# A change to a kernel

A Trainium2 kernel in Tile for eight cores. Each change is traced through the code before it is run; then its result is given, and at the end why.

## The inputs

From the reference program:

~~~python
D_MODEL = 2048
BATCH = 1
SEQ = 256
DEPTH = 1
HEAD_DIM = 128
N_HEADS = D_MODEL // HEAD_DIM
N_HEADS_SB = N_HEADS // 2
N_HEADS_DIL = N_HEADS - N_HEADS_SB
D_SB = N_HEADS_SB * HEAD_DIM
D_DIL = N_HEADS_DIL * HEAD_DIM
QKV_WIDTH = 3 * (D_SB + D_DIL)
DILATED_BRANCHES = ((128, 1), (512, 4), (2048, 16))
QUERY_BLOCK = 128
D_FF = 5504
CONV_WIDTH = 3
ROPE_THETA = 10000.0
RMS_EPS = 1e-6
kernel_name = 'hybrid_stickbreaking_dilated_convffn_layer'
_drawn_inputs = setup_float32
def setup_float32(seed: int = 0) -> dict:
    key = jax.random.key(0)
    ks = jax.random.split(key, 16)
    f32 = jnp.float32
    def gain(k, n):
        return 1.0 + 0.05 * jax.random.normal(k, (DEPTH, n), f32)
    return {
        'x': jax.random.normal(ks[0], (BATCH, SEQ, D_MODEL), f32),
        'pre_mix_gain': gain(ks[1], D_MODEL),
        'post_mix_gain': gain(ks[2], D_MODEL),
        'pre_ffn_gain': gain(ks[3], D_MODEL),
        'post_ffn_gain': gain(ks[4], D_MODEL),
        'w_in': jax.random.normal(ks[5], (DEPTH, D_MODEL, QKV_WIDTH), f32) * D_MODEL ** -0.5,
        'sb_out_gain': gain(ks[6], D_SB),
        'dil_out_gain': gain(ks[7], D_DIL),
        'w_out': jax.random.normal(ks[8], (DEPTH, D_SB + D_DIL, D_MODEL), f32) * (D_SB + D_DIL) ** -0.5,
        'w_up': jax.random.normal(ks[9], (DEPTH, D_MODEL, 2 * D_FF), f32) * D_MODEL ** -0.5,
        'conv_w': jax.random.normal(ks[10], (DEPTH, CONV_WIDTH, 2 * D_FF), f32) * CONV_WIDTH ** -0.5,
        'conv_b': 0.02 * jax.random.normal(ks[11], (DEPTH, 2 * D_FF), f32),
        'w_down': jax.random.normal(ks[12], (DEPTH, D_FF, D_MODEL), f32) * D_FF ** -0.5,
    }
def setup_float32(seed=0):
    import zlib
    import numpy as np
    out = dict(_drawn_inputs(seed))
    spreads = {}
    factors = {'conv_b': 3.435}
    for name, (base, spread) in spreads.items():
        noise = np.random.default_rng([zlib.crc32(name.encode()), seed]).standard_normal(out[name].shape)
        drawn = base * np.exp(spread * noise) if base else spread * noise
        out[name] = __import__('jax').numpy.asarray(drawn.astype(out[name].dtype))
    for name, factor in factors.items():
        out[name] = (out[name] * factor).astype(out[name].dtype)
    return out
def setup_inputs():
    return {k: jnp.asarray(v).astype(jnp.bfloat16) for k, v in setup_float32(0).items()}
~~~

## The kernel

This version passes the check below.

~~~python
import math
import numpy as np
import concourse.bass as bass
from concourse import mybir
BF = mybir.dt.bfloat16
F32 = mybir.dt.float32
I32 = mybir.dt.int32
ACT = mybir.ActivationFunctionType
ALU = mybir.AluOpType
AX = mybir.AxisListType
D = 2048
FF = 5504
FL = FF // 8
EPS = 1e-6
NEG = -1e30
CORES = ("core_a", "core_b", "hbm")
def input_shard_spec():
    return {
        "w_out": (None, None, CORES),
        "w_down": (None, None, CORES),
    }
def _bf16(a):
    import ml_dtypes
    return np.asarray(a, dtype=np.float32).astype(ml_dtypes.bfloat16)
def _constants():
    i = np.arange(128)
    kk, qq = i[:, None], i[None, :]
    def dil_count(d):
        ok = d >= 0
        return (ok & (d <= 128)).astype(int) + (ok & (d % 4 == 0)) + (ok & (d % 16 == 0))
    hi = np.zeros((2, 128, 2, 128), np.float32)
    lo = np.zeros((2, 128, 2, 128), np.float32)
    for b, d in enumerate([qq + 128 - kk, qq - kk]):
        hi[0, :, b] = np.where(d > 0, 0.0, NEG)
        c = dil_count(d)
        lg = np.where(c > 0, np.log(np.maximum(c, 1)), NEG).astype(np.float32)
        h = _bf16(lg).astype(np.float32)
        hi[1, :, b] = h
        lo[1, :, b] = np.where(c > 0, lg - h, 0.0)
    tri = np.where(kk >= qq, -1.0, 0.0)
    ones = np.ones((128, 1), np.float32)
    inv = 10000.0 ** (-np.arange(0, 128, 2, dtype=np.float32) / np.float32(128))
    ang = np.arange(256, dtype=np.float32)[None, :] * inv.astype(np.float32)[:, None]
    cos = np.concatenate([np.cos(ang), np.cos(ang)], 0)
    sin = np.concatenate([np.sin(ang), np.sin(ang)], 0)
    rot = np.zeros((128, 128), np.float32)
    for d in range(64):
        rot[d + 64, d] = -1.0
        rot[d, d + 64] = 1.0
    s = 128.0 ** -0.25
    per = []
    for t in range(2):
        sb, dl = float(t == 0), float(t == 1)
        per.append(np.concatenate([
            (cos if t else np.ones_like(cos)) * s, (sin if t else np.zeros_like(sin)) * s, rot, ones * sb, ones * dl,
            hi[t].reshape(128, 256), lo[t].reshape(128, 256), tri * sb,
        ], 1))
    per = np.stack([per[r // 4] for r in range(8)])
    return _bf16(per), _bf16(np.eye(128))
def kernel(tc, ins, outs):
    nc = tc.nc
    out = outs[0]
    per_np, eye_np = _constants()
    per_d = nc.inline_tensor(per_np, name="per_core_tables")
    eye_d = nc.inline_tensor(eye_np, name="eye_table")
    WP = per_np.shape[2]
    sp, dve, act, pe, pool = nc.sync, nc.vector, nc.scalar, nc.tensor, nc.gpsimd
    from contextlib import ExitStack
    with ExitStack() as st:
        sb = st.enter_context(tc.sbuf_pool(name="sb", bufs=1))
        ps = st.enter_context(tc.psum_pool(name="ps", bufs=1))
        def T(shape, dt, name, tag=None):
            return sb.tile(shape, dt, name=name, **({"tag": tag} if tag else {}))
        def PS(shape, dt, name, bank):
            return ps.tile(shape, dt, name=name, tag=f"bank{bank}")
        HV = range(2)
        og = [T([128, 2, 8, 128], BF, f"og{h}") for h in HV]
        mg = [T([128, 8, 256], BF, f"mg{h}") for h in HV]
        sg1 = [T([8, 128], F32, f"sga{h}") for h in HV]
        sg2 = [T([8, 256], F32, f"sgb{h}") for h in HV]
        yg = [[T([128, 8, 256], BF, f"yg{h}{p}") for p in range(3)] for h in HV]
        fg = [T([128, 8, 256], BF, f"fg{h}") for h in HV]
        tg = [T([128, 8, 2], F32, f"tg{h}") for h in HV]
        xg = [b[:].rearrange("p i r t -> p (i r t)").rearrange("p (r c) -> p r c", r=8) for b in og]
        shared_bufs = og + mg + sg1 + sg2 + yg[0] + yg[1] + fg + tg
        cc = st.enter_context(tc.collective(
            replica_groups=[list(range(8))], shared_outs=[b[:] for b in shared_bufs], sems=len(shared_bufs) + 6))
        sems = iter(cc.sems)
        def gather(dst, mine, rows=False):
            dst = dst[:]
            s = next(sems)
            inc = cc.remote_dma_broadcast_einops(dst, mine, remote_sem=s,
                                                 repeat="R p f -> S (R p) f" if rows else "R p f -> S p R f")
            trigger = cc.last_trigger
            cc.wait_inc(s, inc, acquire=[dst])
            return trigger
        eye = T([128, 128], BF, "eye")
        rowsA = T([40, 128], BF, "rowsA")
        act.dma_start(out=eye[:], in_=eye_d[:, :])
        act.dma_start(out=rowsA[0:16, :], in_=ins["pre_mix_gain"].rearrange("o (k p) -> (o k) p", p=128))
        act.dma_start(out=rowsA[16:32, :], in_=ins["pre_ffn_gain"].rearrange("o (k p) -> (o k) p", p=128))
        act.preload_act_table_set("natural_log_exp_and_others")
        x = ins["x"][0]
        xs = T([128, 2, 2048], BF, "xs", tag="xs")
        for c in range(4):
            sp.dma_start(out=xs[:, :, c * 512:(c + 1) * 512], in_=x.rearrange("(h p) c -> p h c", p=128)[:, :, c * 512:(c + 1) * 512])
        pid = sp.partition_id()
        c256 = pid * 256
        w_in = ins["w_in"][0].rearrange("(k p) c -> p k c", p=128)
        woff = (pid % 4) * 256 + (pid // 4) * 3072
        hoff = (pid % 4) * 256
        win = [T([128, 4, 3, 256], BF, f"win{k}", tag=f"w{k}") for k in range(4)]
        def load_win(kc, g):
            return sp.dma_start(out=win[kc][:, :, g, :], in_=w_in[:, kc * 4:kc * 4 + 4, bass.ds(woff + g * 1024, 256)])
        tab = T([128, WP], BF, "tab")
        per_r = per_d[bass.ds(pid, 1), :, :].rearrange("o p w -> (o p) w")
        for kc in range(4):
            for g in range(2):
                load_win(kc, g)
        sp.dma_start(out=tab[:, 0:642], in_=per_r[:, 0:642])
        load_win(0, 2)
        sp.dma_start(out=tab[:, 642:], in_=per_r[:, 642:])
        bulk = [load_win(kc, 2) for kc in range(1, 4)]
        for row, name, off in ((32, "post_mix_gain", c256), (34, "pre_ffn_gain", c256), (36, "sb_out_gain", hoff), (38, "dil_out_gain", hoff)):
            sp.dma_start(out=rowsA[row:row + 2, :], in_=ins[name][:, bass.ds(off, 256)].rearrange("o (k p) -> (o k) p", p=128))
        xo = T([128, 2, 256], BF, "xo")
        bulk.append(sp.dma_start(out=xo[:], in_=x.rearrange("(h p) c -> p h c", p=128)[:, :, bass.ds(c256, 256)]))
        def sync_after(i, j, why):
            tc.add_manual_dep(i.ins, j.ins.name, mybir.DependencyInfo(mybir.DependencyClass.Sync, mybir.DependencyReason.DATA), reason=why)
        def paced(depth=5, **kw):
            i = sp.dma_start(**kw)
            if len(bulk) >= depth:
                sync_after(i, bulk[-depth], "pace bulk loads")
            bulk.append(i)
            return i
        wo = T([128, 16, 256], BF, "wo", tag="xs")
        w_o = ins["w_out"][0].rearrange("(k p) c -> p k c", p=128)
        for i in range(4):
            paced(out=wo[:, i * 4:i * 4 + 4], in_=w_o[:, i * 4:i * 4 + 4])
        g3b = T([128, 256], BF, "g3b")
        sp.dma_start(out=g3b[:], in_=ins["post_ffn_gain"][:, bass.ds(c256, 256)].to_broadcast([128, 256]))
        rowsB = T([8, FL], BF, "rowsB")
        cw, cb = ins["conv_w"][0], ins["conv_b"]
        fo = pid * FL
        for g in range(2):
            o = fo + g * FF
            sp.dma_start(out=rowsB[g * 4:g * 4 + 3, :], in_=cw[:, bass.ds(o, FL)])
            sp.dma_start(out=rowsB[g * 4 + 3:g * 4 + 4, :], in_=cb[:, bass.ds(o, FL)])
        w_up = ins["w_up"][0].rearrange("(k p) c -> p k c", p=128)
        wuA = [T([128, 8, 752], BF, f"wuA{i}") for i in range(2)]
        wuB = [T([128, 8, 624], BF, f"wuB{i}") for i in range(2)]
        w_up_loads = []
        for grp in (((wuA, 0, 0, 0, 320), (wuB, 0, 1, 0, 256)), ((wuB, 256, 0, 320, 688),), ((wuA, 320, 1, 256, 688),)):
            for i in range(2):
                for dst, o, g, a, b in grp:
                    for k0 in range(0, 8, 2):
                        w_up_loads.append(paced(out=dst[i][:, k0:k0 + 2, o:o + b - a], in_=w_up[:, i * 8 + k0:i * 8 + k0 + 2, bass.ds(fo + g * FF + a, b - a)]))
        wdt = [T([128, 12, 256], BF, f"wd{i}", tag=f"w{i}") for i in range(4)]
        w_dn = ins["w_down"][0].rearrange("(r f) c -> f r c", r=8)
        tiles = [(0, 128), (128, 256), (320, 448), (448, 576), (576, 688), (256, 320)]
        for j in range(6):
            a, b = tiles[j]
            for r in range(0, 8, 4):
                i, e = divmod(j * 8 + r, 12)
                paced(depth=2, out=wdt[i][0:b - a, e:e + 4, :], in_=w_dn[a:b, r:r + 4])
        def wup(k, g, j):
            a, b = tiles[j]
            if j == 5:
                return wuA[k // 8][:, k % 8, 256:384]
            if g == 0:
                return wuA[k // 8][:, k % 8, a:b] if b <= 320 else wuB[k // 8][:, k % 8, a - 64:b - 64]
            return wuB[k // 8][:, k % 8, a:b] if b <= 256 else wuA[k // 8][:, k % 8, a + 64:b + 64]
        cosT, sinT, rotm, flags = tab[:, 0:256], tab[:, 256:512], tab[:, 512:640], tab[:, 640:642]
        m_hi, m_lo, tri = tab[:, 642:898], tab[:, 898:1154], tab[:, 1154:1282]
        E = mybir.EngineType
        st.enter_context(tc.manual_schedule(engines={E.PE, E.DVE, E.Activation, E.Pool}))
        warm = T([128, 512], BF, "warm")
        dve.memset(warm[:], 0.0)
        eyef = T([128, 128], F32, "eyef")
        ones256 = T([128, 256], BF, "ones256")
        pool.memset(ones256[:], 1.0)
        epsc = T([128, 1], F32, "epsc")
        pool.memset(epsc[:], EPS)
        onesm = T([128, 128], BF, "onesm")
        pool.memset(onesm[:], 1.0 / 128.0)
        ones8 = T([8, 128], F32, "ones8")
        pool.memset(ones8[:], 1.0)
        usA = [T([128, 2, 130], F32, f"usA{j}") for j in range(6)]
        for j in range(6):
            pool.memset(usA[j][:, :, 0:2], 0.0)
        ys = [[T([128, 2, 128], BF, f"ys{h}{p}") for p in range(3)] for h in HV]
        for h in HV:
            pool.memset(ys[h][2][:], 0.0)
        pool.tensor_copy(eyef[:], eye[:])
        def keep_warm(n, bank):
            w = PS([128, 512], F32, "wps", bank)
            for _ in range(n):
                pe.matmul(w[:], lhsT=warm[:, 0:128], rhs=warm[:], start=True, stop=True)
        keep_warm(7, 3)
        gA = T([128, 40], F32, "gA")
        hT = T([128, 16, 256], BF, "hT", tag="hT")
        x2T = T([128, 16, 256], BF, "x2T", tag="x2T")
        sxp = T([128, 2, 4], F32, "sxp")
        junk = T([128, 512], BF, "junk")
        qk = [PS([128, 4, 128], F32, f"qk{h}", h) for h in HV]
        ptx = []
        def x2_chunk(q):
            for kk in range(4):
                k = q * 4 + kk
                if q < 2:
                    act.activation(x2T[:, k, :], ptx[q][:, kk, :], ACT.Copy, scale=gA[:, 16 + k:17 + k])
                else:
                    dve.tensor_scalar(out=x2T[:, k, :], in0=ptx[q][:, kk, :], scalar1=gA[:, 16 + k:17 + k], scalar2=None, op0=ALU.mult)
        for q in range(4):
            ptx.append(PS([128, 4, 256], BF, f"ptx{q}", 4 + q))
            for h in HV:
                for kk in range(4):
                    k = q * 4 + kk
                    pe.transpose(ptx[q][:, kk, h * 128:(h + 1) * 128], xs[:, h, k * 128:(k + 1) * 128], eye[:])
            if q == 0:
                pt = PS([128, 32], BF, "ptA", 2)
                pe.transpose(pt[:], rowsA[0:32, :], eye[0:32, 0:32])
                dve.tensor_copy(gA[:, 0:32], pt[:])
            for h in HV:
                act.activation(junk[:], xs[:, h, q * 512:(q + 1) * 512], ACT.Square, accum_out=sxp[:, h, q:q + 1])
            for kk in range(4):
                k = q * 4 + kk
                dve.tensor_scalar(out=hT[:, k, :], in0=ptx[q][:, kk, :], scalar1=gA[:, k:k + 1], scalar2=None, op0=ALU.mult)
        x2_chunk(0)
        def qk_mm(h, ks):
            for k in ks:
                for n in range(4):
                    i, g = divmod(n, 2)
                    pe.matmul(qk[h][:, n, :], lhsT=win[k // 4][:, k % 4, g, i * 128:(i + 1) * 128], rhs=hT[:, k, h * 128:(h + 1) * 128],
                              start=(k == 0 and n == 0), stop=(k == 15 and n == 3))
        def v_mm(h, ks):
            for k in ks:
                pe.matmul(vp[h][:], lhsT=hT[:, k, h * 128:(h + 1) * 128], rhs=win[k // 4][:, k % 4, 2, :],
                          start=(k == 0), stop=(k == 15))
        sx = T([128, 2], F32, "sx")
        x2_chunk(2)
        dve.reduce_sum(out=sx[:], in_=sxp[:], axis=AX.X)
        def rsqrt_mean(dst, src, tmp):
            act.activation(tmp, src, ACT.Ln, scale=1.0 / D, bias=epsc[:])
            return act.activation(dst, tmp, ACT.Exp, scale=-0.5)
        sxb = T([128, 256], F32, "sxb")
        r0b = T([128, 256], BF, "r0b")
        cosr = T([128, 256], BF, "cosr")
        sinr = T([128, 256], BF, "sinr")
        f32t = T([128, 256], F32, "f32t")
        keep_warm(3, 3)
        qk_mm(0, range(0, 4))
        qk_mm(1, range(0, 2))
        qk_mm(0, range(4, 8))
        qk_mm(1, range(2, 4))
        qk_mm(0, range(8, 12))
        x2_chunk(1)
        spx = PS([128, 256], F32, "spx", 3)
        for h in HV:
            pe.matmul(spx[:, h * 128:(h + 1) * 128], lhsT=sx[:, h:h + 1].to_broadcast([128, 128]), rhs=eyef[:], start=True, stop=True)
        rsqrt_mean(r0b[:], spx[:], f32t[:])
        r0 = T([128, 2], F32, "r0")
        r0t = T([128, 2], F32, "r0t")
        qk_mm(0, range(12, 16))
        def each(name, shape, dt, tag=None):
            return [T(shape, dt, f"{name}{h}", tag=tag and f"{tag}{h}") for h in HV]
        q0, t1, t2 = each("q0_", [128, 4, 128], BF, "gl"), each("t1_", [128, 4, 128], BF, "ta"), each("t2_", [128, 4, 128], BF, "tb")
        qr = [T([128, 4, 128], BF, f"qr{h}") for h in HV]
        za, spl, P = ([T([128, 2, 1 + h, 128], dt, f"{n}{h}", tag=f"{n}{h}") for h in HV] for n, dt in (("za", F32), ("spl", BF), ("P", BF)))
        mx, dg, sq = each("mx", [128, 2], F32), each("dgm", [128, 2, 128], BF), each("sq", [128, 2, 2, 128], BF)
        d2, oT, vs = each("d2_", [128, 2, 128], F32), each("oT", [128, 2, 128], BF), each("vs", [128, 256], BF)
        TS = [slice(h * 128, (h + 1) * 128) for h in HV]
        isf = T([128, 2], F32, "isf")
        nall, ndil, dones, sones = (T([128, 128], BF, n) for n in ("nall", "ndil", "dones", "sones"))
        def bc(ap, n, at=1):
            shape = list(ap.shape)
            shape.insert(at, n)
            return ap.unsqueeze(at).to_broadcast(shape)
        def rope_a(h):
            act.activation(q0[h][:], qk[h][:], ACT.Copy)
            dve.tensor_tensor(out=t1[h][:], in0=q0[h][:], in1=bc(cosr[:, TS[h]], 4), op=ALU.mult)
        def rope_b(h, bank):
            rp = PS([128, 4, 128], F32, f"rp{h}", bank)
            pe.matmul(rp[:], lhsT=rotm, rhs=q0[h][:], start=True, stop=True)
            dve.tensor_tensor(out=t2[h][:], in0=rp[:], in1=bc(sinr[:, TS[h]], 4), op=ALU.mult)
            dve.tensor_tensor(out=qr[h][:], in0=t1[h][:], in1=t2[h][:], op=ALU.add)
        def scores(name, h, last, bank):
            t = PS([128, 2, 1 + h, 128], F32, f"{name}{h}", bank)
            a = 0 if h else 128
            for n, m in enumerate((m_hi, m_lo)):
                pe.matmul(t[:].rearrange("p i b q -> p i (b q)"), lhsT=eye[:], rhs=bc(m[:, a:256], 2), start=(n == 0), stop=False)
            for i in HV:
                for b in range(1 + h):
                    pe.matmul(t[:, i, b, :], lhsT=qr[b][:, 2 * i + 1, :], rhs=qr[h][:, 2 * i, :], start=False, stop=(last and i == 1 and b == h))
            return t
        def sp_a(h, z):
            dve.tensor_scalar(out=za[h][:].bitcast(I32), in0=z[:].bitcast(I32), scalar1=0x7fffffff, scalar2=None, op0=ALU.bitwise_and)
            act.activation(za[h][:], za[h][:], ACT.Exp, scale=-1.0)
            act.activation(za[h][:], za[h][:], ACT.Ln, bias=1.0)
        def sp_b(h, z):
            dve.scalar_tensor_tensor(out=spl[h][:], in0=z[:], scalar=0.0, in1=za[h][:], op0=ALU.max, op1=ALU.add)
        def row_max(h, bank):
            t = PS([128, 2, 128 * (1 + h)], F32, f"zq{h}", bank)
            for b in range(1 + h):
                m = m_hi[:, 0:128] if b < h else m_hi[:, 128:256]
                pe.matmul(t[:, :, b * 128:(b + 1) * 128], lhsT=m, rhs=bc(eye[:], 2), start=(b == 0), stop=False)
            for i in HV:
                for b in range(1 + h):
                    pe.matmul(t[:, i, b * 128:(b + 1) * 128], lhsT=qr[h][:, 2 * i, :], rhs=qr[b][:, 2 * i + 1, :], start=False, stop=(i == 1 and b == h))
            return t
        def max_dg(h, t):
            dve.reduce_max(out=mx[h][:], in_=t[:], axis=AX.X)
            for i in HV:
                dve.tensor_scalar(out=dg[h][:, i, :], in0=eye[:], scalar1=mx[h][:, i:i + 1], scalar2=None, op0=ALU.mult)
        def probs(h, z2):
            pe.matmul(z2[:], lhsT=ndil[:], rhs=bc(dg[h][:], 1 + h, 2), start=False, stop=False)
            if h:
                pe.matmul(z2[:, :, 0, :], lhsT=nall[:], rhs=spl[h][:, :, 1, :], start=False, stop=False)
            pe.matmul(z2[:], lhsT=tri, rhs=spl[h][:], start=False, stop=True)
            act.activation(P[h][:], z2[:], ACT.Exp)
        def heads_a(h, bank):
            n = PS([128, 2, 2, 128], F32, f"nd{h}", bank)
            for i in HV:
                for b in range(1 + h):
                    pe.matmul(n[:, 0, i, :], lhsT=vs[b][:, i * 128:(i + 1) * 128], rhs=P[h][:, i, b, :], start=(b == 0), stop=(b == h))
            pe.matmul(n[:, 1], lhsT=sones[:], rhs=ones256[:], start=True, stop=False)
            for b in range(1 + h):
                pe.matmul(n[:, 1], lhsT=dones[:], rhs=P[h][:, :, b, :], start=False, stop=(b == h))
            act.activation(sq[h][:, 0], n[:, 0], ACT.Square)
            act.activation(sq[h][:, 1], n[:, 1], ACT.Square, scale=math.sqrt(EPS))
            return n
        def heads_b(h, n, bank):
            ss = PS([128, 2, 128], F32, f"ss{h}", bank)
            for a in range(2):
                pe.matmul(ss[:], lhsT=onesm[:], rhs=sq[h][:, a], start=(a == 0), stop=(a == 1))
            act.activation(d2[h][:], ss[:], ACT.Ln)
            act.activation(d2[h][:], d2[h][:], ACT.Exp, scale=-0.5)
        def heads_c(h, n):
            for i in HV:
                dve.scalar_tensor_tensor(out=oT[h][:, i, :], in0=n[:, 0, i, :], scalar=hg[:, i:i + 1], in1=d2[h][:, i, :], op0=ALU.mult, op1=ALU.mult)
                gather(og[h][:, i], oT[h][:, i])
        x2_chunk(3)
        dve.tensor_tensor(out=cosr[:], in0=r0b[:], in1=cosT, op=ALU.mult)
        dve.tensor_tensor(out=sinr[:], in0=r0b[:], in1=sinT, op=ALU.mult)
        pool.tensor_copy(isf[:], flags)
        for t, src, col, m in ((nall, ones256, 0, -1.0), (ndil, ones256, 1, -1.0), (dones, ones256, 1, 1.0), (sones, onesm, 0, 1.0)):
            pool.tensor_scalar(out=t[:], in0=src[:, 0:128], scalar1=isf[:, col:col + 1], scalar2=m, op0=ALU.mult, op1=ALU.mult)
        rope_a(0)
        act.activation(sxb[:], spx[:], ACT.Copy)
        rsqrt_mean(r0[:], sx[:], r0t[:])
        qk_mm(1, range(4, 6))
        rope_b(0, 4)
        vp = [PS([128, 256], F32, "vp0", 2)]
        v_mm(0, range(0, 8))
        zA = scores("z", 0, True, 5)
        sp_a(0, zA)
        zqA = row_max(0, 6)
        max_dg(0, zqA)
        sp_b(0, zA)
        yA = scores("y", 0, False, 7)
        v_mm(0, range(8, 16))
        act.activation(vs[0][:], vp[0][:], ACT.Copy, scale=r0[:, 0:1])
        probs(0, yA)
        hg = T([128, 2], F32, "hg")
        gg = T([128, 2], F32, "gg")
        ptb = PS([128, 8], BF, "ptb", 3)
        pe.transpose(ptb[:], rowsA[32:40, :], eye[32:40, 32:40])
        dve.tensor_copy(gA[:, 32:40], ptb[:])
        dve.tensor_scalar(out=hg[:], in0=gA[:, 36:38], scalar1=isf[:, 0:1], scalar2=None, op0=ALU.mult)
        dve.scalar_tensor_tensor(out=hg[:], in0=gA[:, 38:40], scalar=isf[:, 1:2], in1=hg[:], op0=ALU.mult, op1=ALU.add)
        dve.tensor_tensor(out=gg[:], in0=gA[:, 32:34], in1=gA[:, 34:36], op=ALU.mult)
        qk_mm(1, range(6, 7))
        nA = heads_a(0, 0)
        qk_mm(1, range(7, 9))
        heads_b(0, nA, 4)
        heads_c(0, nA)
        qk_mm(1, range(9, 16))
        rope_a(1)
        vp.append(PS([128, 256], F32, "vp1", 3))
        v_mm(1, range(0, 8))
        rope_b(1, 5)
        xoT = T([128, 2, 256], BF, "xoT")
        def own_x(bank):
            pxo = PS([128, 2, 256], BF, "pxo", bank)
            for c in range(2):
                for h in HV:
                    pe.transpose(pxo[:, c, TS[h]], xo[:, h, c * 128:(c + 1) * 128], eye[:])
            act.activation(xoT[:], pxo[:], ACT.Copy)
        ms, sqm, mraw, m1 = (each(n, [128, 2, 128], BF) for n in ("ms", "sqm", "mraw", "m1"))
        prod = each("prod", [128, 2, 2, 128], BF)
        st1, st2r = each("st1", [1, 128], F32), each("st2r", [1, 256], F32)
        def out_proj(h, banks):
            mp = [PS([128, 128], F32, f"mp{h}{c}", banks[c]) for c in range(2)]
            for i in range(2):
                for c in range(2):
                    for r in range(8):
                        pe.matmul(mp[c][:], lhsT=wo[:, 2 * r + i, c * 128:(c + 1) * 128], rhs=og[h][:, i, r, :],
                                  start=(i == 0 and r == 0), stop=(i == 1 and r == 7))
            for c in range(2):
                act.activation(sqm[h][:, c], mp[c][:], ACT.Square)
                dve.tensor_scalar(out=ms[h][:, c], in0=mp[c][:], scalar1=gg[:, c:c + 1], scalar2=None, op0=ALU.mult)
            return mp
        def mix_send(h, mp, bank):
            s1 = PS([1, 128], F32, f"s1_{h}", bank)
            for c in range(2):
                pe.matmul(s1[:], lhsT=ones256[:, 0:1], rhs=sqm[h][:, c], start=(c == 0), stop=(c == 1))
            act.activation(st1[h][:], s1[:], ACT.Copy)
            gather(sg1[h], st1[h][:], rows=True)
            for c in range(2):
                act.activation(mraw[h][:, c], mp[c][:], ACT.Copy)
            return gather(mg[h], ms[h][:].rearrange("p c t -> p (c t)"))
        def cross_a0(h):
            for c in range(2):
                dve.tensor_scalar(out=m1[h][:, c], in0=mraw[h][:, c], scalar1=gA[:, 32 + c:33 + c], scalar2=None, op0=ALU.mult)
        def cross_a(h):
            dve.tensor_tensor(out=prod[h][:, :, 0], in0=m1[h][:], in1=xoT[:, :, TS[h]], op=ALU.mult)
            dve.tensor_tensor(out=prod[h][:, :, 1], in0=m1[h][:], in1=m1[h][:], op=ALU.mult)
        def cross_b(h, bank):
            s2 = PS([1, 256], F32, f"s2_{h}", bank)
            for c in range(2):
                pe.matmul(s2[:], lhsT=ones256[:, 0:1], rhs=prod[h][:, c], start=(c == 0), stop=(c == 1))
            dve.tensor_copy(st2r[h][:], s2[:])
            gather(sg2[h], st2r[h][:], rows=True)
        r1w = each("r1w", [128, 128], BF)
        r1f, tq, r2s = (each(n, [128, 128], F32) for n in ("r1f", "tq", "r2s"))
        r1t, r2t = (each(n, [128, 128], F32, "rt") for n in ("r1t", "r2t"))
        x1T = T([128, 2, 16, 128], BF, "x1T", tag="hT")
        def mix_norm(h, bank):
            p = PS([128, 128], F32, f"sm{h}", bank)
            pe.matmul(p[:], lhsT=ones8[:], rhs=sg1[h][:], start=True, stop=True)
            rsqrt_mean(r1w[h][:], p[:], r1t[h][:])
            act.activation(r1f[h][:], r1t[h][:], ACT.Exp, scale=-0.5)
        def x1_chunk(h, q):
            a, b = ((0, 2), (2, 6), (6, 10), (10, 16))[q]
            dst = x1T[:, h, a:b, :]
            dve.tensor_tensor(out=dst, in0=mg[h][:, a // 2:b // 2].rearrange("p r (c t) -> p (r c) t", c=2), in1=bc(r1w[h][:], b - a), op=ALU.mult)
            dve.tensor_tensor(out=dst, in0=dst, in1=x2T[:, a:b, TS[h]], op=ALU.add)
        def x1_norm(h, bank):
            p = PS([128, 2, 128], F32, f"sn{h}", bank)
            pe.matmul(p[:], lhsT=ones8[:], rhs=sg2[h][:], start=True, stop=True)
            t = tq[h][:]
            dve.tensor_tensor(out=t, in0=r1f[h][:], in1=p[:, 1], op=ALU.mult)
            dve.scalar_tensor_tensor(out=t, in0=p[:, 0], scalar=2.0, in1=t, op0=ALU.mult, op1=ALU.add)
            dve.tensor_tensor(out=t, in0=t, in1=r1f[h][:], op=ALU.mult)
            dve.tensor_tensor(out=t, in0=t, in1=sxb[:, TS[h]], op=ALU.add)
            return rsqrt_mean(r2s[h][:], t, r2t[h][:])
        x1o = [T([128, 256], BF, f"x1o{h}") for h in HV]
        def residual_a(h):
            pool.tensor_tensor(out=m1[h][:], in0=m1[h][:], in1=bc(r1w[h][:], 2), op=ALU.mult)
        def residual_b(h, bank):
            mn = PS([128, 256], F32, f"mn{h}", bank)
            pe.matmul(mn[:], lhsT=eye[:], rhs=xo[:, h, :], start=True, stop=False)
            for c in range(2):
                pe.matmul(mn[:, TS[c]], lhsT=m1[h][:, c], rhs=eye[:], start=False, stop=(c == 1))
            act.activation(x1o[h][:], mn[:], ACT.Copy)
            gather(xg[h], x1o[h][:])
        gB = T([128, 48], F32, "gB")
        def conv_params(bank):
            ptc = PS([128, 7, 8], BF, "ptc", bank)
            for j, (a, b) in enumerate(tiles[:5] + [(256, 384), (192, 320)]):
                pe.transpose(ptc[0:b - a, j, :], rowsB[:, a:b], eye[0:8, 0:8])
            return ptc
        def conv_params_copy(ptc):
            dve.tensor_copy(gB[:, 0:32], ptc[:, 0:4, :].rearrange("p j s -> p (j s)"))
            dve.tensor_copy(gB[0:112, 32:40], ptc[0:112, 4, :])
            dve.tensor_copy(gB[0:64, 40:44], ptc[0:64, 5, 0:4])
            dve.tensor_copy(gB[64:128, 40:44], ptc[64:128, 6, 4:8])
        class Tile:
            def __init__(self, j, h, bank, acc):
                self.j, self.h, self.bank, self.tag = j, h, bank, acc
                self.n = tiles[j][1] - tiles[j][0] if j < 5 else 128
                self.G = 1 if j == 5 else 2
                self.u = None
            def mm(self, ks=range(16), gs=(0, 1)):
                if self.u is None:
                    self.u = PS([128, 2, 128], F32, f"u{self.j}{self.h}", self.bank)
                    self.first = True
                for k in ks:
                    for g in gs[:self.G]:
                        pe.matmul(self.u[0:self.n, g, :], lhsT=wup(k, g, self.j), rhs=x1T[:, self.h, k, :],
                                  start=self.first, stop=(k == 15 and g == self.G - 1))
                        self.first = False
            def conv_a(self):
                n, G, j, h = self.n, self.G, self.j, self.h
                self.us = us = usA[j] if h == 0 else T([128, 2, 130], F32, f"usB{j}", tag=("za1", "spl1")[j % 2])
                if h:
                    pool.tensor_copy(us[0:n, 0:G, 0:2], usA[j][0:n, 0:G, 128:130])
                dve.tensor_tensor(out=us[0:n, 0:G, 2:130], in0=self.u[0:n, 0:G, :], in1=bc(r2s[h][0:n, :], G), op=ALU.mult)
                self.acc = T([128, 2, 128], F32, f"acc{j}{h}", tag=self.tag)
                for g in range(G):
                    col = j * 8 + g * 4
                    act.activation(self.acc[0:n, g], us[0:n, g, 2:130], ACT.Identity, scale=gB[0:n, col + 2:col + 3], bias=gB[0:n, col + 3:col + 4])
            def tap(self, g, tap):
                n, col = self.n, self.j * 8 + g * 4 + tap
                dve.scalar_tensor_tensor(out=self.acc[0:n, g], in0=self.us[0:n, g, tap:tap + 128], scalar=gB[0:n, col:col + 1], in1=self.acc[0:n, g], op0=ALU.mult, op1=ALU.add)
            def conv_b(self, split=False):
                n = self.n
                split = split and self.G == 2
                if split:
                    t = T([128, 128], F32, f"tap{self.j}{self.h}", tag=("za0", "P1")[self.j % 2])
                    col = self.j * 8 + 4
                    act.activation(t[0:n], self.us[0:n, 1, 0:128], ACT.Copy, scale=gB[0:n, col:col + 1])
                for g in range(self.G):
                    self.tap(g, 1)
                    if g == 0 or not split:
                        self.tap(g, 0)
                if split:
                    pool.tensor_tensor(out=self.acc[0:n, 1], in0=self.acc[0:n, 1], in1=t[0:n], op=ALU.add)
            def gelu(self):
                self.gl = T([128, 128], F32, f"gel{self.j}{self.h}", tag=f"gl{self.j % 2}")
                if self.j < 5:
                    return act.activation(self.gl[0:self.n], self.acc[0:self.n, 0], ACT.Gelu_apprx_tanh)
                return act.activation(self.gl[64:128], self.acc[0:64, 0], ACT.Gelu_apprx_tanh)
            def send(self):
                j, n, y = self.j, self.n, ys[self.h][self.j // 2]
                if j < 5:
                    pool.tensor_tensor(out=y[0:n, j % 2], in0=self.gl[0:n], in1=self.acc[0:n, 1], op=ALU.mult)
                else:
                    pool.tensor_tensor(out=y[0:64, 1], in0=self.gl[64:128], in1=self.acc[64:128, 0], op=ALU.mult)
                if j % 2:
                    gather(yg[self.h][j // 2], y[:].rearrange("p a t -> p (a t)"))
        def down(h, f, cols, j):
            n = tiles[j][1] - tiles[j][0]
            for r in range(8):
                pe.matmul(f, lhsT=yg[h][j // 2][0:n, r, TS[j % 2]], rhs=wdt[(j * 8 + r) // 12][0:n, (j * 8 + r) % 12, cols],
                          start=(j == 0 and r == 0), stop=(j == 5 and r == 7))
        mp = out_proj(0, (0, 2))
        mgA = mix_send(0, mp, 6)
        sync_after(w_up_loads[15], mgA, "keep the queue short for the mix exchange")
        v_mm(1, range(8, 16))
        zB = scores("z", 1, True, 7)
        act.activation(vs[1][:], vp[1][:], ACT.Copy, scale=r0[:, 1:2])
        sp_a(1, zB)
        cross_a0(0)
        zqB = row_max(1, 4)
        own_x(5)
        cross_a(0)
        max_dg(1, zqB)
        sp_b(1, zB)
        yB = scores("y", 1, False, 6)
        mix_norm(0, 3)
        ptc = conv_params(4)
        conv_params_copy(ptc)
        probs(1, yB)
        cross_b(0, 5)
        x1_chunk(0, 0)
        x1_chunk(0, 1)
        TAGS = ("ta0", "tb0", "ta1", "tb1")
        A = [Tile(j, 0, (0, 2, 4, 5, 6, 0)[j], TAGS[(0, 1, 2, 3, 0, 1)[j]]) for j in range(6)]
        B = [Tile(j, 1, (1, 3, 2, 4, 5, 6)[j], TAGS[(2, 3, 0, 1, 2, 3)[j]]) for j in range(6)]
        for q, ks in enumerate((range(0, 2), range(2, 6), range(6, 10), range(10, 16))):
            A[0].mm(ks)
            A[1].mm(ks)
            if q == 0:
                nB = heads_a(1, 1)
                x1_chunk(0, 2)
                x1_chunk(0, 3)
            if q == 1:
                heads_b(1, nB, 3)
                heads_c(1, nB)
            if q == 2:
                x1_norm(0, 4)
        A[0].conv_a()
        A[1].conv_a()
        A[2].mm(gs=(0,))
        A[3].mm(gs=(0,))
        A[0].conv_b()
        A[1].conv_b()
        mp = out_proj(1, (1, 3))
        A[4].mm(range(8), gs=(0,))
        mix_send(1, mp, 7)
        cross_a0(1)
        cross_a(1)
        A[4].mm(range(8, 16), gs=(0,))
        cross_b(1, 7)
        A[2].mm(gs=(1,))
        mix_norm(1, 7)
        A[2].conv_a()
        A[3].mm(range(8), gs=(1,))
        x1_chunk(1, 0)
        x1_chunk(1, 1)
        A[3].mm(range(8, 16), gs=(1,))
        last = x1_norm(1, 7)
        with tc.issue_after(last.ins):
            act.preload_act_table_set("gelu_apprx_tanh_and_others")
        x1_chunk(1, 2)
        x1_chunk(1, 3)
        for t in A[0:2]:
            t.gelu()
            t.send()
        A[3].conv_a()
        A[2].conv_b()
        seq = A[2:] + B
        for n, t in enumerate(seq):
            if n + 1 < len(seq) and n:
                nx = seq[n + 1]
                nx.mm(gs=(1,) if nx is A[4] else (0, 1))
                nx.conv_a()
            if t is not A[2]:
                t.conv_b(True)
            last = t.gelu()
            if n:
                seq[n - 1].send()
            if n in (2, 3):
                residual_a(n - 2)
            if n in (5, 6):
                residual_b(n - 5, 7)
        with tc.issue_after(last.ins):
            act.preload_act_table_set("natural_log_exp_and_others")
        seq[-1].send()
        st2 = [T([128, 2], F32, f"st2{h}") for h in HV]
        for h in HV:
            dve.memset(st2[h][:], 0.0)
        fs = [T([128, 256], BF, f"fs{h}") for h in HV]
        s2 = T([128, 2], F32, "s2")
        r3 = T([128, 2], F32, "r3")
        r3t = T([128, 2], F32, "r3t")
        fin = T([128, 2, 2048], BF, "fin", tag="hT")
        sc = T([128, 2, 512], BF, "sc", tag="x2T")
        pieces = [[slice(0, 256)], TS]
        for h in HV:
            for a, cols in enumerate(pieces[h]):
                w = cols.stop - cols.start
                f = PS([128, w], F32, f"fp{h}{a}", 1 + h + a)
                for j in range(6):
                    down(h, f[:], cols, j)
                act.activation(junk[:, 0:w], f[:], ACT.Square, accum_out=st2[h][:, a:a + 1])
                if a == len(pieces[h]) - 1:
                    gather(tg[h], st2[h][:])
                dve.tensor_tensor(out=fs[h][:, cols], in0=f[:], in1=g3b[:, cols], op=ALU.mult)
                gather(fg[h][:, :, cols], fs[h][:, cols])
            dve.reduce_sum(out=s2[:, h:h + 1], in_=tg[h][:].rearrange("p r s -> p (r s)"), axis=AX.X)
            rsqrt_mean(r3[:, h:h + 1], s2[:, h:h + 1], r3t[:, h:h + 1])
            def cut(c):
                return [t.rearrange("p r c -> p (r c)")[:, c * 512:(c + 1) * 512] for t in (
                    fin[:, h].rearrange("p (r c) -> p r c", c=256), xg[h], fg[h][:])]
            def store(c):
                sp.dma_start(out=out[0, h * 128:(h + 1) * 128, c * 512:(c + 1) * 512], in_=fin[:, h, c * 512:(c + 1) * 512])
            for n, c in enumerate((1, 3)):
                o, x1, f = cut(c)
                act.activation(sc[:, n], f, ACT.Copy, scale=r3[:, h:h + 1])
                o0, x10, f0 = cut(c - 1)
                dve.scalar_tensor_tensor(out=o0, in0=f0, scalar=r3[:, h:h + 1], in1=x10, op0=ALU.mult, op1=ALU.add)
                store(c - 1)
                dve.tensor_tensor(out=o, in0=sc[:, n], in1=x1, op=ALU.add)
                store(c)
~~~

## The check

Each version is built for the chip and then run in the instruction-level simulator with its race detector on. The run must end, and the outputs must be finite and agree with the reference within bounds. A version can fail by a data race, a semaphore race, a deadlock, NaN or inf, wrong values, a read of memory that it has not written, or a refusal by the build. The simulator fills memory that was never written with NaN and refuses most reads of bytes that still belong to an earlier tile. Tile gives a tile its slot at its first write; tiles of one tag take their slots in the order in which the code first writes them, while other ready work may be reordered; a deadlock over slots is found when the kernel is built.

## Change 1, to the kernel above

~~~diff
--- before.py
+++ after.py
@@ -227,10 +227,12 @@
                 k = q * 4 + kk
                 dve.tensor_scalar(out=hT[:, k, :], in0=ptx[q][:, kk, :], scalar1=gA[:, k:k + 1], scalar2=None, op0=ALU.mult)
         x2_chunk(0)
-        def qk_mm(h, ks):
+        def qk_mm(h, ks, gs=(0, 1)):
             for k in ks:
                 for n in range(4):
                     i, g = divmod(n, 2)
+                    if g not in gs:
+                        continue
                     pe.matmul(qk[h][:, n, :], lhsT=win[k // 4][:, k % 4, g, i * 128:(i + 1) * 128], rhs=hT[:, k, h * 128:(h + 1) * 128],
                               start=(k == 0 and n == 0), stop=(k == 15 and n == 3))
         def v_mm(h, ks):
@@ -238,7 +240,6 @@
                 pe.matmul(vp[h][:], lhsT=hT[:, k, h * 128:(h + 1) * 128], rhs=win[k // 4][:, k % 4, 2, :],
                           start=(k == 0), stop=(k == 15))
         sx = T([128, 2], F32, "sx")
-        x2_chunk(2)
         dve.reduce_sum(out=sx[:], in_=sxp[:], axis=AX.X)
         def rsqrt_mean(dst, src, tmp):
             act.activation(tmp, src, ACT.Ln, scale=1.0 / D, bias=epsc[:])
@@ -252,16 +253,17 @@
         qk_mm(0, range(0, 4))
         qk_mm(1, range(0, 2))
         qk_mm(0, range(4, 8))
-        qk_mm(1, range(2, 4))
-        qk_mm(0, range(8, 12))
-        x2_chunk(1)
         spx = PS([128, 256], F32, "spx", 3)
         for h in HV:
             pe.matmul(spx[:, h * 128:(h + 1) * 128], lhsT=sx[:, h:h + 1].to_broadcast([128, 128]), rhs=eyef[:], start=True, stop=True)
         rsqrt_mean(r0b[:], spx[:], f32t[:])
         r0 = T([128, 2], F32, "r0")
         r0t = T([128, 2], F32, "r0t")
-        qk_mm(0, range(12, 16))
+        qk_mm(0, range(8, 12))
+        x2_chunk(1)
+        x2_chunk(2)
+        for g in range(2):
+            qk_mm(0, range(12, 16), (g,))
         def each(name, shape, dt, tag=None):
             return [T(shape, dt, f"{name}{h}", tag=tag and f"{tag}{h}") for h in HV]
         q0, t1, t2 = each("q0_", [128, 4, 128], BF, "gl"), each("t1_", [128, 4, 128], BF, "ta"), each("t2_", [128, 4, 128], BF, "tb")
@@ -294,7 +296,7 @@
                     pe.matmul(t[:, i, b, :], lhsT=qr[b][:, 2 * i + 1, :], rhs=qr[h][:, 2 * i, :], start=False, stop=(last and i == 1 and b == h))
             return t
         def sp_a(h, z):
-            dve.tensor_scalar(out=za[h][:].bitcast(I32), in0=z[:].bitcast(I32), scalar1=0x7fffffff, scalar2=None, op0=ALU.bitwise_and)
+            act.activation(za[h][:], z[:], ACT.Abs)
             act.activation(za[h][:], za[h][:], ACT.Exp, scale=-1.0)
             act.activation(za[h][:], za[h][:], ACT.Ln, bias=1.0)
         def sp_b(h, z):
@@ -318,26 +320,27 @@
                 pe.matmul(z2[:, :, 0, :], lhsT=nall[:], rhs=spl[h][:, :, 1, :], start=False, stop=False)
             pe.matmul(z2[:], lhsT=tri, rhs=spl[h][:], start=False, stop=True)
             act.activation(P[h][:], z2[:], ACT.Exp)
-        def heads_a(h, bank):
-            n = PS([128, 2, 2, 128], F32, f"nd{h}", bank)
+        def heads_a(h, bank, bank2):
+            den = PS([128, 2, 128], F32, f"den{h}", bank2)
+            pe.matmul(den[:], lhsT=sones[:], rhs=ones256[:], start=True, stop=False)
+            for b in range(1 + h):
+                pe.matmul(den[:], lhsT=dones[:], rhs=P[h][:, :, b, :], start=False, stop=(b == h))
+            act.activation(sq[h][:, 1], den[:], ACT.Square, scale=math.sqrt(EPS))
+            n = PS([128, 2, 128], F32, f"nd{h}", bank)
             for i in HV:
                 for b in range(1 + h):
-                    pe.matmul(n[:, 0, i, :], lhsT=vs[b][:, i * 128:(i + 1) * 128], rhs=P[h][:, i, b, :], start=(b == 0), stop=(b == h))
-            pe.matmul(n[:, 1], lhsT=sones[:], rhs=ones256[:], start=True, stop=False)
-            for b in range(1 + h):
-                pe.matmul(n[:, 1], lhsT=dones[:], rhs=P[h][:, :, b, :], start=False, stop=(b == h))
-            act.activation(sq[h][:, 0], n[:, 0], ACT.Square)
-            act.activation(sq[h][:, 1], n[:, 1], ACT.Square, scale=math.sqrt(EPS))
+                    pe.matmul(n[:, i, :], lhsT=vs[b][:, i * 128:(i + 1) * 128], rhs=P[h][:, i, b, :], start=(b == 0), stop=(b == h))
+            act.activation(sq[h][:, 0], n[:], ACT.Square)
             return n
         def heads_b(h, n, bank):
             ss = PS([128, 2, 128], F32, f"ss{h}", bank)
-            for a in range(2):
-                pe.matmul(ss[:], lhsT=onesm[:], rhs=sq[h][:, a], start=(a == 0), stop=(a == 1))
+            for a in (1, 0):
+                pe.matmul(ss[:], lhsT=onesm[:], rhs=sq[h][:, a], start=(a == 1), stop=(a == 0))
             act.activation(d2[h][:], ss[:], ACT.Ln)
             act.activation(d2[h][:], d2[h][:], ACT.Exp, scale=-0.5)
         def heads_c(h, n):
             for i in HV:
-                dve.scalar_tensor_tensor(out=oT[h][:, i, :], in0=n[:, 0, i, :], scalar=hg[:, i:i + 1], in1=d2[h][:, i, :], op0=ALU.mult, op1=ALU.mult)
+                dve.scalar_tensor_tensor(out=oT[h][:, i, :], in0=n[:, i, :], scalar=hg[:, i:i + 1], in1=d2[h][:, i, :], op0=ALU.mult, op1=ALU.mult)
                 gather(og[h][:, i], oT[h][:, i])
         x2_chunk(3)
         dve.tensor_tensor(out=cosr[:], in0=r0b[:], in1=cosT, op=ALU.mult)
@@ -348,7 +351,7 @@
         rope_a(0)
         act.activation(sxb[:], spx[:], ACT.Copy)
         rsqrt_mean(r0[:], sx[:], r0t[:])
-        qk_mm(1, range(4, 6))
+        qk_mm(1, range(2, 4))
         rope_b(0, 4)
         vp = [PS([128, 256], F32, "vp0", 2)]
         v_mm(0, range(0, 8))
@@ -369,12 +372,12 @@
         dve.tensor_scalar(out=hg[:], in0=gA[:, 36:38], scalar1=isf[:, 0:1], scalar2=None, op0=ALU.mult)
         dve.scalar_tensor_tensor(out=hg[:], in0=gA[:, 38:40], scalar=isf[:, 1:2], in1=hg[:], op0=ALU.mult, op1=ALU.add)
         dve.tensor_tensor(out=gg[:], in0=gA[:, 32:34], in1=gA[:, 34:36], op=ALU.mult)
-        qk_mm(1, range(6, 7))
-        nA = heads_a(0, 0)
-        qk_mm(1, range(7, 9))
+        qk_mm(1, range(4, 5))
+        nA = heads_a(0, 0, 6)
+        qk_mm(1, range(5, 7))
         heads_b(0, nA, 4)
         heads_c(0, nA)
-        qk_mm(1, range(9, 16))
+        qk_mm(1, range(7, 16))
         rope_a(1)
         vp.append(PS([128, 256], F32, "vp1", 3))
         v_mm(1, range(0, 8))
@@ -444,16 +447,18 @@
             dve.tensor_tensor(out=t, in0=t, in1=r1f[h][:], op=ALU.mult)
             dve.tensor_tensor(out=t, in0=t, in1=sxb[:, TS[h]], op=ALU.add)
             return rsqrt_mean(r2s[h][:], t, r2t[h][:])
-        x1o = [T([128, 256], BF, f"x1o{h}") for h in HV]
+        x1o = T([128, 2, 256], BF, "x1o")
         def residual_a(h):
             pool.tensor_tensor(out=m1[h][:], in0=m1[h][:], in1=bc(r1w[h][:], 2), op=ALU.mult)
-        def residual_b(h, bank):
-            mn = PS([128, 256], F32, f"mn{h}", bank)
-            pe.matmul(mn[:], lhsT=eye[:], rhs=xo[:, h, :], start=True, stop=False)
-            for c in range(2):
-                pe.matmul(mn[:, TS[c]], lhsT=m1[h][:, c], rhs=eye[:], start=False, stop=(c == 1))
-            act.activation(x1o[h][:], mn[:], ACT.Copy)
-            gather(xg[h], x1o[h][:])
+        def residual_b(bank):
+            mn = PS([128, 2, 256], F32, "mn", bank)
+            pe.matmul(mn[:], lhsT=eye[:], rhs=xo[:], start=True, stop=False)
+            for h in HV:
+                for c in range(2):
+                    pe.matmul(mn[:, h, TS[c]], lhsT=m1[h][:, c], rhs=eye[:], start=False, stop=(h == 1 and c == 1))
+            act.activation(x1o[:], mn[:], ACT.Copy)
+            for h in HV:
+                gather(xg[h], x1o[:, h])
         gB = T([128, 48], F32, "gB")
         def conv_params(bank):
             ptc = PS([128, 7, 8], BF, "ptc", bank)
@@ -526,25 +531,21 @@
                           start=(j == 0 and r == 0), stop=(j == 5 and r == 7))
         mp = out_proj(0, (0, 2))
         mgA = mix_send(0, mp, 6)
-        sync_after(w_up_loads[15], mgA, "keep the queue short for the mix exchange")
+        sync_after(w_up_loads[11], mgA, "keep the queue short for the mix exchange")
         v_mm(1, range(8, 16))
         zB = scores("z", 1, True, 7)
         act.activation(vs[1][:], vp[1][:], ACT.Copy, scale=r0[:, 1:2])
+        cross_a0(0)
+        mix_norm(0, 3)
         sp_a(1, zB)
-        cross_a0(0)
         zqB = row_max(1, 4)
         own_x(5)
-        cross_a(0)
+        yB = scores("y", 1, False, 6)
+        x1_chunk(0, 0)
         max_dg(1, zqB)
+        keep_warm(2, 0)
+        x1_chunk(0, 1)
         sp_b(1, zB)
-        yB = scores("y", 1, False, 6)
-        mix_norm(0, 3)
-        ptc = conv_params(4)
-        conv_params_copy(ptc)
-        probs(1, yB)
-        cross_b(0, 5)
-        x1_chunk(0, 0)
-        x1_chunk(0, 1)
         TAGS = ("ta0", "tb0", "ta1", "tb1")
         A = [Tile(j, 0, (0, 2, 4, 5, 6, 0)[j], TAGS[(0, 1, 2, 3, 0, 1)[j]]) for j in range(6)]
         B = [Tile(j, 1, (1, 3, 2, 4, 5, 6)[j], TAGS[(2, 3, 0, 1, 2, 3)[j]]) for j in range(6)]
@@ -552,17 +553,23 @@
             A[0].mm(ks)
             A[1].mm(ks)
             if q == 0:
-                nB = heads_a(1, 1)
                 x1_chunk(0, 2)
+            if q == 1:
+                probs(1, yB)
                 x1_chunk(0, 3)
-            if q == 1:
-                heads_b(1, nB, 3)
-                heads_c(1, nB)
+                cross_a(0)
+                cross_b(0, 5)
             if q == 2:
-                x1_norm(0, 4)
+                nB = heads_a(1, 1, 7)
+        heads_b(1, nB, 3)
+        heads_c(1, nB)
+        A[2].mm(range(0, 8), gs=(0,))
+        x1_norm(0, 4)
+        A[2].mm(range(8, 16), gs=(0,))
+        ptc = conv_params(5)
+        conv_params_copy(ptc)
         A[0].conv_a()
         A[1].conv_a()
-        A[2].mm(gs=(0,))
         A[3].mm(gs=(0,))
         A[0].conv_b()
         A[1].conv_b()
@@ -588,6 +595,8 @@
         for t in A[0:2]:
             t.gelu()
             t.send()
+        for h in HV:
+            residual_a(h)
         A[3].conv_a()
         A[2].conv_b()
         seq = A[2:] + B
@@ -601,10 +610,8 @@
             last = t.gelu()
             if n:
                 seq[n - 1].send()
-            if n in (2, 3):
-                residual_a(n - 2)
-            if n in (5, 6):
-                residual_b(n - 5, 7)
+            if n == 4:
+                residual_b(7)
         with tc.issue_after(last.ins):
             act.preload_act_table_set("natural_log_exp_and_others")
         seq[-1].send()
~~~

### Trace

**Step 1. Inventory, in diff order.**
- `qk_mm` gains `gs`, which filters g; it touches PSUM tiles qk0 and qk1 (banks 0, 1).
- `x2_chunk(2)` moves from before `reduce_sum` to after `x2_chunk(1)`; it reads ptx2 (bank 6).
- spx (bank 3) moves ahead of `qk_mm(0, range(8, 12))`; k 12..15 for half 0 is issued per g.
- `sp_a` replaces the DVE bit mask with `ACT.Abs`; it reads z and writes za.
- `heads_a` splits into den (bank2) and nd (bank), with nd now [128, 2, 128]; `heads_b` swaps its order; `heads_c` re-indexes.
- The `qk_mm(1, ...)` ranges are re-cut; `heads_a(0, 0, 6)` puts den0 in bank 6.
- x1o becomes one tile; `residual_b(bank)` handles both halves in one bank.
- The pacing edge moves from `w_up_loads[15]` to `w_up_loads[11]`.
- The section around `sp_a(1)` is reordered: `mix_norm(0, 3)`, x1 chunks and `keep_warm(2, 0)`.
- The q loop and its tail are reordered: `probs(1)`, `cross_a/b(0)`, `heads_a(1, 1, 7)`, `heads_b/c(1)`, A[2], `x1_norm(0, 4)`, `conv_params(5)`.
- `residual_a` moves before `A[3].conv_a()`; `residual_b(7)` runs at n == 4.

**Step 2. `qk_mm` with gs.** Does the split leave a start or stop in the wrong place? `start=(k == 0 and n == 0)` fires in the first call. For k = 12..15, g = 0 issues n = 0, 2, then g = 1 issues n = 1, 3, so (15, 3), which carries stop, is still last. Half 1 covers 0–2, 2–4, 4–5, 5–7, 7–16: all 16 k, once each. The Trainium skill's PSUM page says that a matmul without the first flag overwrites where the bit is clear, so one start per bank serves all four n. Sound.

**Step 3. Moved readers of ptx.** `x2_chunk(2)` reads bank 6 before `row_max(0, 6)` writes zq0. `x2_chunk(1)` reads bank 5 before `scores("z", 0, True, 5)`. In bank 3, spx is last read by `act.activation(sxb[:], spx[:], ACT.Copy)`, ahead of ptb. All three close by order.

**Step 4. `ACT.Abs`.** It reads fp32 PSUM and writes fp32 SBUF, which ScalarE may do. The ScalarE page names abs among the fillers in every table set. A masked 1e30 gives exp = 0 and ln(1) = 0, the same value as the bit mask gave.

**Step 5. Heads.** den0 takes bank 6 after `max_dg(0, zqA)` has read zq0, and nd0 takes bank 0 after `rope_a(0)` has read qk0. In nd, the start for i = 1 clears bits only after i = 0's group is complete. In `heads_b`, a = 1 starts and a = 0 stops. `heads_c` reads `n[:, i, :]`, matching the new shape. Values hold.

**Step 6. residual.** mn is 2 × 256 × 4 = 2048 bytes, one bank, and its first matmul streams 512 columns, the limit. xg aliases og, so could another core overwrite og[1] while it is read? x1o needs m1 scaled by r1w[1], which needs sg1[1] from every core, sent after `sqm[1]`, hence after that core's `out_proj(1)` reads. The chain orders it. `residual_a(h)` follows `cross_a(h)` and `mix_norm(h)` for both halves.

**Step 7. Pacing.** Loads 8..11 are wuA[1], so load 11 and the loads paced after it wait for mgA. mgA needs only `out_proj(0)` and the og gathers, and no w_up weight is read before `A[0].mm`. No cycle appears in the printed lines.

**Step 8. Section around `sp_a(1)`.** In bank 3, vp1 is read by `act.activation(vs[1][:], ...)` before sm0 is written. In bank 0, `keep_warm(2, 0)` follows the mraw copies in `mix_send(0, ...)`, and its tile ends before `A[0].mm`. x1T takes the "hT" slot after `v_mm(1, range(8, 16))`, already earlier on PE. In bank 4, zq1 is read by `max_dg(1, zqB)`. These pass.

**Step 9. q loop.** cross_b(0) uses bank 5 after pxo has been copied; den1 uses bank 7 after `sp_b(1, zB)`; nd1 uses bank 1 after qk1; `probs(1, yB)` precedes `heads_a(1, 1, 7)`. No live tile is overrun here.

**Step 10. After the q loop: bank 4.** The lines are:
`A[2].mm(range(0, 8), gs=(0,))`
`x1_norm(0, 4)`
`A[2].mm(range(8, 16), gs=(0,))`
A's banks are `(0, 2, 4, 5, 6, 0)[j]`, so A[2] uses bank 4. The first call creates `PS([128, 2, 128], F32, "u20", 4)` and writes it, taking tag "bank4". `x1_norm` then runs `p = PS([128, 2, 128], F32, "sn0", 4)`, the same tag in a pool with `bufs=1`.

Could sn0 share the bank, since the two tiles together hold 2 KiB? No: one tag with one buffer is one slot, whatever the size.

Could u20 be released before sn0's matmul? Its release depends on all accessors. Those include k = 8..15 for g = 0, all of g = 1 in `A[2].mm(gs=(1,))`, and the read in `A[2].conv_a()`. All are printed after `x1_norm(0, 4)`.

Could PE run those matmuls first? `tc.manual_schedule(engines={E.PE, ...})` covers PE, so the printed order should stand. Even with reordering, u20's g = 1 result is read by `conv_a`, on DVE behind x1_norm's DVE reads of sn0. So sn0's matmul waits for u20's release, and u20's remaining matmuls wait behind sn0's matmul: a cycle. In the version before, `x1_norm(0, 4)` ran at q == 2, before u20's first write.

**Step 11. Remaining places.** ptc in bank 5 is copied out before `A[3].mm` writes that bank. mp10 and mp11 in banks 1 and 3 follow nd1's and ss1's readers. `residual_b(7)` follows the last reader of sn1.

**Step 12. Weighing.** The one fault is the slot cycle on bank4 between u20 and sn0. It depends on no timing, and slots are resolved at build, so it should be met before any value is computed. The forecast is a deadlock.

Verdict before the run: it deadlocks (chance of passing: 3 in 100).

### Result

The version deadlocked.

~~~text
concourse.bass_interp.DeadlockException: Deadlock detected!
Tile sn0_876 (needed by I-877, InstMatmult from kernel.py::443) is waiting for a slot of tag 'bank4' of pool 'ps' (bufs=1); all of that tag's slots are held by u20_867.
If the tiles on a line above must be live at the same time, raise bufs= for their tag or give some of them another tag.
Core 0, ins I-878, InstTensorTensor from kernel.py::445 deadlocked waiting for instruction I-877, InstMatmult from kernel.py::443 to complete in instruction I-878
Core 0, ins I-879, InstTensorScalarPtr from kernel.py::446 deadlocked waiting for instruction I-877, InstMatmult from kernel.py::443 to complete in instruction I-879
Core 0, ins I-879, InstTensorScalarPtr from kernel.py::446 deadlocked waiting for instruction I-878, InstTensorTensor from kernel.py::445 to complete in instruction I-879
Core 0, ins I-880, InstTensorTensor from kernel.py::447 deadlocked waiting for instruction I-879, InstTensorScalarPtr from kernel.py::446 to complete in instruction I-880
Core 0, ins I-881, InstTensorTensor from kernel.py::448 deadlocked waiting for instruction I-880, InstTensorTensor from kernel.py::447 to complete in instruction I-881
Core 0, ins I-882, InstActivation from kernel.py::245 deadlocked waiting for instruction I-881, InstTensorTensor from kernel.py::448 to complete in instruction I-882
Core 0, ins I-883, InstActivation from kernel.py::246 deadlocked waiting for instruction I-882, InstActivation from kernel.py::245 to complete in instruction I-883
Core 0, ins I-884, InstMatmult from kernel.py::485 deadlocked waiting for instruction I-877, InstMatmult from kernel.py::443 to start in instruction I-884
Core 0, ins I-885, InstMatmult from kernel.py::485 deadlocked waiting for instruction I-884, InstMatmult from kernel.py::485 to start in instruction I-885
Core 0, ins I-886, InstMatmult from kernel.py::485 deadlocked waiting f
~~~

## Trying a fix

Step 10 found this fault: sn0_876, needed by matmul I-877, waits for the single "bank4" slot held by u20_867, whose later matmuls and conv_a read follow I-877. The repair gives sn0 bank 7, where den1 is finished; no other printed placement repeats the slip.

~~~diff
--- before.py
+++ after.py
@@ -565,5 +565,5 @@
         heads_c(1, nB)
         A[2].mm(range(0, 8), gs=(0,))
-        x1_norm(0, 4)
+        x1_norm(0, 7)
         A[2].mm(range(8, 16), gs=(0,))
         ptc = conv_params(5)
~~~

Bank 7's den1 is last read by the Square in heads_a(1, 1, 7), before sn0's first write. DVE reads sn0 before out_proj(1), and s1_1 takes the bank later. sn0 fills 1 KiB of one bank and SBUF does not grow. Banks 1, 3, 5 and 6 keep their owners. The remaining risk is a second fault among the reordered gathers that the build deadlock hid; the recount finds none. Chance of passing: 91 in 100.

The patched version passed the check.

The pass confirms that moving `sn0` to bank 7 cures the fault for the check, with every reordering of the change kept; the patched version was not run on a chip. Bank 7's next tile, `s1_1` in `mix_send(1, mp, 7)`, now has to follow the DVE reads of `sn0`, but the kernel orders it so in any case: its matmul reads `sqm[1]`, which ScalarE writes after the `Ln` of `x1_norm(0, 7)`, and that `Ln` needs the result of those DVE reads. By the printed order bank 6, free after the Exp in `probs(1, yB)`, would also do, but no run tested it.

## Why change 1 failed

The rule is one slot per tag at `bufs=1`, taken at first write: the code and the message both show the single slot, and the check states when it is taken. Before the change, `x1_norm(0, 4)` ran at `q == 2`, ahead of the first write of A[2]'s tile, so bank 4 changed owner only after DVE had read `sn0`.

On a chip. The build stops while the instructions are being ordered, so no program exists and nothing reaches a chip.

The trace in hindsight. Step 10 decided it: it computed A[2]'s bank as 4, listed the remaining accessors and put `x1_norm(0, 4)` between the two halves. Its doubt whether PE might run the later matmuls first is settled by I-884, which waits for I-877 to start. The patched version keeps the remaining changes unaltered and passes, which agrees with the closings in steps 2 to 9 and 11.

To carry over. When a call with its own PSUM tile is put between another tile's first write and its last use, the final read included, compare the two bank tags. At `bufs=1` the new tile cannot have the slot before that last use, so the two cannot share a tag when the last use is ordered behind the new tile's own instructions.
